# A change to a kernel

A Trainium2 kernel in Tile. Each change is traced through the code before it is run; then its result is given, and at the end why.

## The reference

~~~python
import math
import jax, jax.numpy as jnp
from jax import lax
import numpy as np
D_MODEL = 2048
BATCH = 1
SEQ = 2048
DEPTH = 1
D_MIX = D_MODEL
C_CONV = D_MIX // 2
HEAD_DIM = 64
N_HEADS = (D_MIX - C_CONV) // HEAD_DIM
N_KV = 2
GROUP = N_HEADS // N_KV
ATTN_W = N_HEADS * HEAD_DIM
KV_W = N_KV * HEAD_DIM
CONV_WIDTH = 31
WINDOW = 128
BLOCK = 128
LN_EPS = 1e-5
NEG_INF = -1e30
DEEPNORM_ALPHA = (2 * DEPTH) ** 0.25
DEEPNORM_BETA = (8 * DEPTH) ** -0.25
SPLIT_SIZES = (C_CONV, C_CONV, C_CONV, ATTN_W, KV_W, KV_W, ATTN_W)
D_IN = sum(SPLIT_SIZES)
SPLIT_POINTS = tuple(int(p) for p in np.cumsum(SPLIT_SIZES)[:-1])
kernel_name = "hybrid_conformer_conv_swa_sink_deepnorm"
def layer_norm(x, g, b):
    xf = x.astype(jnp.float32)
    mu = jnp.mean(xf, axis=-1, keepdims=True)
    var = jnp.mean(jnp.square(xf - mu), axis=-1, keepdims=True)
    y = (xf - mu) * lax.rsqrt(var + LN_EPS)
    return (y * g.astype(jnp.float32) + b.astype(jnp.float32)).astype(x.dtype)
def conformer_conv_branch(u_val, u_glu, conv_w, conv_b, ln_g, ln_b):
    h = u_val * jax.nn.sigmoid(u_glu)
    h = lax.conv_general_dilated(
        h, conv_w[:, None, :].astype(h.dtype), window_strides=(1,),
        padding=[(CONV_WIDTH - 1, 0)],
        dimension_numbers=("NWC", "WIO", "NWC"),
        feature_group_count=C_CONV) + conv_b
    h = layer_norm(h, ln_g, ln_b)
    return jax.nn.silu(h)
def swa_sink_attention(q, k, v, sinks):
    B, S, _ = q.shape
    nb = S // BLOCK
    q = q.reshape(B, nb, BLOCK, N_KV, GROUP, HEAD_DIM)
    k = k.reshape(B, nb, BLOCK, N_KV, HEAD_DIM)
    v = v.reshape(B, nb, BLOCK, N_KV, HEAD_DIM)
    pad = ((0, 0), (1, 0), (0, 0), (0, 0), (0, 0))
    kk = jnp.concatenate([jnp.pad(k, pad)[:, :-1], k], axis=2)
    vv = jnp.concatenate([jnp.pad(v, pad)[:, :-1], v], axis=2)
    scale = HEAD_DIM ** -0.5
    scores = jnp.einsum("bnqkgd,bnskd->bnkgqs", q, kk).astype(jnp.float32) * scale
    qi = jnp.arange(BLOCK)[:, None]
    si = jnp.arange(2 * BLOCK)[None, :]
    diff = qi + BLOCK - si
    band = (diff >= 0) & (diff < WINDOW)
    blk = jnp.arange(nb)[:, None, None]
    valid = band[None] & ((blk > 0) | (si >= BLOCK)[None])
    scores = jnp.where(valid[None, :, None, None], scores, NEG_INF)
    sink = sinks.astype(jnp.float32).reshape(1, 1, N_KV, GROUP, 1, 1)
    m = jnp.maximum(jnp.max(scores, axis=-1, keepdims=True), sink)
    p = jnp.exp(scores - m)
    denom = jnp.sum(p, axis=-1, keepdims=True) + jnp.exp(sink - m)
    probs = (p / denom).astype(vv.dtype)
    out = jnp.einsum("bnkgqs,bnskd->bnqkgd", probs, vv)
    return out.reshape(B, S, ATTN_W)
def hybrid_layer(x, w_in, b_in, conv_w, conv_b, conv_ln_g, conv_ln_b, sinks,
                 w_out, b_out, ln_g, ln_b):
    proj = jnp.einsum("bsd,de->bse", x, w_in) + b_in
    c_val, c_glu, c_gate, q, k, v, a_gate = jnp.split(proj, SPLIT_POINTS, axis=-1)
    y_conv = conformer_conv_branch(c_val, c_glu, conv_w, conv_b, conv_ln_g, conv_ln_b)
    y_conv = y_conv * jax.nn.silu(c_gate)
    y_attn = swa_sink_attention(q, k, v, sinks) * jax.nn.silu(a_gate)
    y = jnp.concatenate([y_conv, y_attn], axis=-1)
    y = jnp.einsum("bse,ed->bsd", y, w_out) + b_out
    return layer_norm(DEEPNORM_ALPHA * x + y, ln_g, ln_b)
def setup_inputs(seed: int = 0) -> dict:
    key = jax.random.key(seed)
    ks = jax.random.split(key, 12)
    f32 = jnp.float32
    x = jax.random.normal(ks[0], (BATCH, SEQ, D_MODEL), f32)
    w_in = jax.random.normal(ks[1], (DEPTH, D_MODEL, D_IN), f32) * D_MODEL ** -0.5
    b_in = jax.random.normal(ks[2], (DEPTH, D_IN), f32) * 0.02
    conv_w = jax.random.normal(ks[3], (DEPTH, CONV_WIDTH, C_CONV), f32) * CONV_WIDTH ** -0.5
    conv_b = jax.random.normal(ks[4], (DEPTH, C_CONV), f32) * 0.02
    conv_ln_g = 1.0 + 0.1 * jax.random.normal(ks[5], (DEPTH, C_CONV), f32)
    conv_ln_b = 0.02 * jax.random.normal(ks[6], (DEPTH, C_CONV), f32)
    sinks = 0.5 * jax.random.normal(ks[7], (DEPTH, N_HEADS), f32)
    w_out = (jax.random.normal(ks[8], (DEPTH, D_MIX, D_MODEL), f32)
             * D_MIX ** -0.5 * DEEPNORM_BETA)
    b_out = jax.random.normal(ks[9], (DEPTH, D_MODEL), f32) * 0.02
    ln_g = 1.0 + 0.1 * jax.random.normal(ks[10], (DEPTH, D_MODEL), f32)
    ln_b = 0.02 * jax.random.normal(ks[11], (DEPTH, D_MODEL), f32)
    return {"x": x, "w_in": w_in, "b_in": b_in, "conv_w": conv_w, "conv_b": conv_b,
            "conv_ln_g": conv_ln_g, "conv_ln_b": conv_ln_b, "sinks": sinks,
            "w_out": w_out, "b_out": b_out, "ln_g": ln_g, "ln_b": ln_b}
def reference(x, w_in, b_in, conv_w, conv_b, conv_ln_g, conv_ln_b, sinks,
              w_out, b_out, ln_g, ln_b):
    h = x
    for l in range(DEPTH):
        h = hybrid_layer(h, w_in[l], b_in[l], conv_w[l], conv_b[l], conv_ln_g[l],
                         conv_ln_b[l], sinks[l], w_out[l], b_out[l], ln_g[l], ln_b[l])
    return h
_drawn_inputs = setup_inputs
def setup_inputs(seed=0):
    import zlib
    import numpy as np
    out = dict(_drawn_inputs(seed))
    spreads = {}
    factors = {'b_in': 8.0,
     'conv_b': 8.0,
     'conv_ln_g': 3.658,
     'conv_ln_b': 8.0,
     'sinks': 8.0,
     'b_out': 3.325,
     'ln_b': 2.926}
    for name, (base, spread) in spreads.items():
        noise = np.random.default_rng([zlib.crc32(name.encode()), seed]).standard_normal(out[name].shape)
        drawn = base * np.exp(spread * noise) if base else spread * noise
        out[name] = __import__('jax').numpy.asarray(drawn.astype(out[name].dtype))
    for name, factor in factors.items():
        out[name] = (out[name] * factor).astype(out[name].dtype)
    return out
~~~

## The kernel

This version passes the check below. Parts that the changes do not touch are left out, as marked.

~~~python
from collections import deque
import concourse.bass as bass
import concourse.tile as tile
from concourse import mybir
from concourse.masks import make_identity, make_lower_triangular, make_upper_triangular
from concourse._compat import with_exitstack
F32 = mybir.dt.float32
F32R = mybir.dt.float32r
I32 = mybir.dt.int32
U32 = mybir.dt.uint32
AF = mybir.ActivationFunctionType
ALU = mybir.AluOpType
AX = mybir.AxisListType
P = 128
S = 2048
D = 2048
CC = 1024
NH = 16
HD = 64
TAPS = 31
EPS = 1e-5
ALPHA = 2.0 ** 0.25
NEG = -1e30
SC = 512
NCH = S // SC
# ... lines 26 to 41 stand in the diff
    nc = tc.nc
    V, A, G, T = nc.vector, nc.scalar, nc.gpsimd, nc.tensor
    ORDER = col_tiles()
    const = ctx.enter_context(tc.tile_pool(name="const", bufs=1))
    slots = ctx.enter_context(tc.tile_pool(name="slots", bufs=NSLOT))
    wraw = ctx.enter_context(tc.tile_pool(name="wraw", bufs=3))
    wspl = ctx.enter_context(tc.tile_pool(name="wspl", bufs=3))
    hpool = ctx.enter_context(tc.tile_pool(name="hpool", bufs=3))
    small = ctx.enter_context(tc.tile_pool(name="small", bufs=4))
    dram = ctx.enter_context(tc.tile_pool(name="dram", bufs=1, space=bass.MemoryType.DRAM))
# ... lines 52 to 54 left out
    ps_pt = ctx.enter_context(tc.tile_pool(name="ps_pt", bufs=1, space=bass.MemoryType.PSUM))
    ps_pv = ctx.enter_context(tc.tile_pool(name="ps_pv", bufs=1, space=bass.MemoryType.PSUM))
    queue = []
    def dma(out, in_):
        if queue:
            with tc.issue_after(queue.pop()):
                queue.append(nc.sync.dma_start(out=out, in_=in_).ins)
        else:
            queue.append(nc.sync.dma_start(out=out, in_=in_).ins)
    def slot(name, dt=F32):
        return slots.tile([P, 512], dt, tag="slot", name=name)
    def acc_bank(name):
        return ps_acc.tile([P, 512], F32, tag="acc", name=name)
    def cv_bank(name):
        return ps_cv.tile([P, 512], F32, tag="cv", name=name)
    def left_banks(name):
        return [f(f"{name}_{i}") for i, f in enumerate((acc_bank, acc_bank, cv_bank, cv_bank))]
    def score_banks(name):
        sc = ps_sc.tile([P, 2, 512], F32, tag="sc", name=f"{name}_s")
        return [sc[:, 0, :], sc[:, 1, :]]
    def right_banks(name):
        return score_banks(name) + [ps_pt.tile([P, 512], F32, tag="pt", name=f"{name}_t"),
                                    ps_pv.tile([P, 512], F32, tag="pv", name=f"{name}_v")]
    cst = const.tile([P, NCONST], F32, name="cst")
# ... lines 79 to 81 left out
    make_upper_triangular(nc, m_le, val=1.0, diag=True)
    m_gt = const.tile([P, P], F32, name="m_gt")
    make_lower_triangular(nc, m_gt, val=1.0, diag=False)
    m_jgt = const.tile([P, P], F32, name="m_jgt")
    make_upper_triangular(nc, m_jgt, val=1.0, diag=False)
    ones = const.tile([P, P], F32R, name="ones")
# ... lines 88 to 95 stand in the diff
        G.memset(t[:, 4 * P:5 * P].bitcast(F32), 0.0)
    for t in kl:
        G.memset(t.bitcast(F32), 0.0)
    vt = const.tile([P, 5, 2, P], F32R, name="vt")
    G.memset(vt.bitcast(F32), 0.0)
    def bc(t):
# ... lines 102 to 104 left out
    def copy(dst, src):
        A.activation(out=dst, in_=src, func=AF.Copy)
    def lo_part(eng, dst, src, hi):
        eng.tensor_tensor(out=dst, in0=src, in1=hi.bitcast(F32), op=ALU.subtract)
    def rsqrt_steps(v, y, tmp):
        st = [
            lambda: V.tensor_scalar(out=tmp.bitcast(I32), in0=v.bitcast(I32), scalar1=1, scalar2=None,
                                    op0=ALU.logical_shift_right),
            lambda: V.tensor_scalar(out=y.bitcast(I32), in0=tmp.bitcast(I32), scalar1=-1, scalar2=1597463007,
                                    op0=ALU.mult, op1=ALU.add),
        ]
        for _ in range(3):
            st += [
                lambda: V.tensor_tensor(out=tmp, in0=v, in1=y, op=ALU.mult),
                lambda: V.tensor_tensor(out=tmp, in0=tmp, in1=y, op=ALU.mult),
                lambda: V.tensor_scalar(out=tmp, in0=tmp, scalar1=-0.5, scalar2=1.5, op0=ALU.mult, op1=ALU.add),
                lambda: V.tensor_tensor(out=y, in0=y, in1=tmp, op=ALU.mult),
            ]
        return st
    def half_silu_parts(src, scale, bias, name):
        u, t = slot(name + "u"), slot(name + "t")
        A.activation(out=u, in_=src, func=AF.Identity, scale=scale, bias=bias)
        A.activation(out=t, in_=src, func=AF.Tanh, scale=scale, bias=bias)
        return u, t
    def silu_mul(dst, u, t):
        V.scalar_tensor_tensor(out=dst, in0=t, scalar=1.0, in1=u, op0=ALU.add, op1=ALU.mult)
    xraw = {}
    xs = {}
# ... lines 133 to 146 stand in the diff
        dma(out=cst, in_=consts)
        V.tensor_scalar(out=half[:, 0:42], in0=cst[:, O_BIN:O_BIN + 42], scalar1=0.5, scalar2=None, op0=ALU.mult)
        V.tensor_scalar(out=half[:, 42:58], in0=cst[:, O_CG:O_CG + 16], scalar1=0.5, scalar2=None, op0=ALU.mult)
        V.tensor_scalar(out=nsink, in0=cst[:, O_SK:O_SK + 16], scalar1=-1.0, scalar2=None, op0=ALU.mult)
    def load_x(c, k):
        t = xraw[c, k] = slot(f"xr{c}_{k}")
        dma(out=t, in_=xT[c, k])
    def split_x(c, k):
        t = xraw.pop((c, k))
        hi, lo = slot(f"xh{c}_{k}", F32R), slot(f"xl{c}_{k}", F32R)
# ... lines 157 to 193 stand in the diff
        lo_part(V, lo, src, hi)
    def mean_bcast(key, name):
        hi, lo = st.pop(key)
        ps = cv_bank(name)
        T.matmul(ps, ones, hi, start=True, stop=False)
        T.matmul(ps, ones, lo, start=False, stop=True)
        return ps
    def conv_mean(c):
        ps = mean_bcast("csplit", f"mu{c}")
        mu = slot(f"mus{c}")
# ... lines 204 to 210 stand in the diff
                if j == 0:
                    st["vsum"] = q
                else:
                    s = slot(f"vsum{c}_{j}")
                    G.tensor_tensor(out=s, in0=st["vsum"], in1=q, op=ALU.add)
# ... lines 216 to 238 stand in the diff
            for i in range(2):
                qs = st["q", 2 * r + i][kv]
                o = sc[:, kv * 2 + i, :]
                T.matmul(o, qs[:, b * P:(b + 1) * P], ks[kv][:, b * P:b * P + 256], start=True, stop=False)
                T.matmul(o, qs[:, b * P:(b + 1) * P], kl[kv][:, b * P:b * P + 256], start=False, stop=True)
        pr = slot(f"pr{c}_{r}_{b}")
        p3 = pr.rearrange("p (u j) -> p u j", u=4)
# ... lines 246 to 250 left out
        sm = small.tile([P, 5, 4], F32, tag="sm", name=f"sm{c}_{r}_{b}")
        V.tensor_reduce(out=sm[:, 0, :], in_=p3, op=ALU.max, axis=AX.X)
        V.scalar_tensor_tensor(out=sm[:, 1, :], in0=sm[:, 0, :], scalar=-(HD ** -0.5), in1=nsink[:, 4 * r:4 * r + 4],
                               op0=ALU.mult, op1=ALU.min)
        V.tensor_tensor(out=sm[:, 2, :], in0=sm[:, 1, :], in1=cst[:, O_SK + 4 * r:O_SK + 4 * r + 4], op=ALU.add)
        for u in range(4):
            A.activation(out=p3[:, u, :], in_=p3[:, u, :], func=AF.Exp, scale=HD ** -0.5, bias=sm[:, 1, u:u + 1],
                         accum_out=sm[:, 3, u:u + 1])
# ... lines 259 to 265 stand in the diff
        pt = ps_pt.tile([P, 4, P], F32, tag="pt", name=f"pt{c}_{r}_{b}")
        for u in range(4):
            T.transpose(out=pt[:, u, :], in_=pr[:, u * P:(u + 1) * P], identity=ident)
        res = []
        for n, m in (("c", m_le), ("u", m_gt)):
            raw = slot(f"pm{n}{c}_{r}_{b}")
            hi, lo = slot(f"ph{n}{c}_{r}_{b}", F32R), slot(f"pl{n}{c}_{r}_{b}", F32R)
# ... lines 273 to 277 left out
    def att_values(c, r, b):
        res = st.pop(("pm", r, b))
        pv = ps_pv.tile([P, 2, 256], F32, tag="pv", name=f"pv{c}_{r}_{b}")
        for kv in range(2):
            mv = slice(kv * 256, kv * 256 + 256)
            mm = []
            for n, (hi, lo) in enumerate(res):
                v = vt[:, b + 1 - n]
                mm.append((pv[:, kv, :], v[:, kv, :], hi[:, mv]))
                mm.append((pv[0:HD, kv, :], v[:, kv, 0:HD], lo[:, mv]))
            mm = [mm[0], mm[1], mm[3], mm[2]]
# ... lines 289 to 307 stand in the diff
            u = st["u"] = slot(f"gu{c}_{j}")
            A.activation(out=u, in_=ps, func=AF.Identity, scale=0.5, bias=bh)
# ... lines 310 to 320 stand in the diff
            for kv in range(2):
                rows = slice(kv * HD, (kv + 1) * HD)
                for dst in (rows, slice((1 - kv) * HD, (2 - kv) * HD)):
                    A.activation(out=ks[kv][dst, P:5 * P], in_=ps[rows], func=AF.Identity, bias=b1[rows])
                V.scalar_tensor_tensor(out=kl[kv][rows, P:5 * P], in0=ps[rows], scalar=b1[rows],
                                       in1=ks[kv][rows, P:5 * P].bitcast(F32), op0=ALU.add, op1=ALU.subtract)
        elif kind == "q":
            st["q", j] = [slot(f"q{kv}_{c}_{j}", F32R) for kv in range(2)]
            for kv in range(2):
                qs = st["q", j][kv]
                rows, other = slice(kv * HD, (kv + 1) * HD), slice((1 - kv) * HD, (2 - kv) * HD)
                A.activation(out=qs[rows], in_=ps[rows], func=AF.Identity, bias=b1[rows])
                V.scalar_tensor_tensor(out=qs[other], in0=ps[rows], scalar=b1[rows], in1=qs[rows].bitcast(F32),
                                       op0=ALU.add, op1=ALU.subtract)
        elif kind == "v":
            raw = slot(f"vraw{c}")
            A.activation(out=raw, in_=ps, func=AF.Identity, bias=b1)
            copy(vt[:, 0], vt[:, 4].bitcast(F32))
            pt = ps_pt.tile([P, 4, P], F32, tag="pt", name=f"vT{c}")
            for b in range(NB):
                T.transpose(out=pt[:, b, :], in_=raw[:, b * P:(b + 1) * P], identity=ident)
            for kv in range(2):
                src = pt[:, :, kv * HD:(kv + 1) * HD]
# ... lines 344 to 353 stand in the diff
        return t
    def load_xn(c, s, d):
        t = st["zx", c, s, d] = slot(f"xn{c}_{s}_{d}")
        r = c * SC + s * P
        dma(out=t, in_=x[r:r + P, d * 512:(d + 1) * 512])
    def scale_xn(c, s, d, bo):
        t = st["zx", c, s, d]
        V.scalar_tensor_tensor(out=t, in0=t, scalar=ALPHA, in1=bo, op0=ALU.mult, op1=ALU.add)
# ... lines 362 to 365 left out
        V.bn_stats(out=st["bn", c, s][:, d, :], in_=z)
# ... lines 367 to 373 left out
    def add(a, b):
        V.tensor_tensor(out=a, in0=a, in1=b, op=ALU.add)
    def evac_out(blk, i, dp, tp):
        ps = st["banks", dp][tp]
# ... lines 378 to 393 left out
        elif i == 4:
            add(st["zx", *c21], ps)
            z_done(*c21)
        elif i == 5:
            add(st["zx", *c12], ps)
            add(st["zx", *c22], ps)
# ... lines 400 to 458 stand in the diff
        w = small.tile([P, 4, 4], F32, tag="w", name=f"w{c}_{ss[0]}")
        for k, s in enumerate(ss):
            V.bn_aggr(out=mv[:, k, :], in_=st["bn", c, s])
        V.tensor_scalar(out=w[:, 0, 0:n], in0=mv[:, 0:n, 1], scalar1=EPS, scalar2=None, op0=ALU.add)
        for f in rsqrt_steps(w[:, 0, 0:n], w[:, 1, 0:n], w[:, 2, 0:n]):
            f()
# ... lines 465 to 471 left out
        V.scalar_tensor_tensor(out=z, in0=z, scalar=mean, in1=st["g", d], op0=ALU.subtract, op1=ALU.mult)
        V.scalar_tensor_tensor(out=z, in0=z, scalar=rstd, in1=st["b", d], op0=ALU.mult, op1=ALU.add)
    def store(c, s, d):
        r = c * SC + s * P
        dma(out=out[r:r + P, d * 512:(d + 1) * 512], in_=st.pop(("z", c, s, d)))
    def out_norm(c):
        units = [(d, s) for d in range(4) for s in range(4)]
        def first():
            norm_small(c, range(4))
            load_gb(c, 0)
            for d, s in units[:2]:
                load_z(c, s, d)
        def fin(n):
            def f():
                if n + 2 < 16:
                    d, s = units[n + 2]
                    load_z(c, s, d)
                if n < 16:
                    d, s = units[n]
                    if s == 0 and d < 3:
                        load_gb(c, d + 1)
                    norm_unit(c, s, d)
                if n >= 2:
                    d, s = units[n - 2]
# ... lines 496 to 511 stand in the diff
        whole = slice(0, 1024)
        if s[0] == "first":
            return [(whole, w_first[s[2]])]
        if s[0] == "in":
# ... lines 516 to 527 stand in the diff
        t = raws[n] = wraw.tile([P, 1024], F32, tag="raw", name=f"wr{n}")
        for cols, src in w_src(n):
            for i in range(parts):
                w = slice(i * 1024 // parts, (i + 1) * 1024 // parts) if parts > 1 else cols
# ... lines 532 to 541 stand in the diff
            dma(out=t.bitcast(F32), in_=lo_src(n))
    def split_w(n, parts=1):
        if n > TAIL or n in splits:
            return
        t = raws[n]
        hi = wspl.tile([P, 1024], F32R, tag="wh", name=f"wh{n}")
        lo = los[n] if has_lo(n) else wspl.tile([P, 1024], F32R, tag="wl", name=f"wl{n}")
# ... lines 549 to 554 left out
        splits[n] = ((hi[:, 0:512], hi[:, 512:1024]), (lo[:, 0:512], lo[:, 512:1024]))
    def tail_w(n):
        raw, hi, lo = ([slot(f"w{x}{n}_{i}", F32 if x == "r" else F32R) for i in range(2)] for x in "rhl")
        src = w_src(n)[0][1]
# ... lines 559 to 563 left out
        splits[n] = (hi, lo)
        def split():
            for r, h, l in zip(raw, hi, lo):
                copy(h, r)
                if not has_lo(n):
                    lo_part(G, l, r, h)
        st["tailw", n] = split
    att = {}
    def at(n, *what):
# ... lines 573 to 620 stand in the diff
        v, y, tmp, nmu = (w[:, k:k + 1] for k in range(4))
        mean = mv[:, 0:1]
        V.bn_aggr(out=mv, in_=st["bn", c, s])
        V.tensor_scalar(out=v, in0=mv[:, 1:2], scalar1=EPS, scalar2=None, op0=ALU.add)
        V.tensor_scalar(out=nmu, in0=mean, scalar1=-1.0, scalar2=None, op0=ALU.mult)
        for f in rsqrt_steps(v, y, tmp)[:2]:
# ... lines 627 to 631 left out
        V.scalar_tensor_tensor(out=tmp, in0=v, scalar=y, in1=y, op0=ALU.mult, op1=ALU.mult)
        V.tensor_scalar(out=nmu, in0=tmp, scalar1=0.375, scalar2=-1.25, op0=ALU.mult, op1=ALU.add)
        V.tensor_scalar(out=tmp, in0=tmp, scalar1=nmu, scalar2=1.875, op0=ALU.mult, op1=ALU.add)
        V.tensor_tensor(out=y, in0=y, in1=tmp, op=ALU.mult)
        V.scalar_tensor_tensor(out=tmp, in0=v, scalar=y, in1=y, op0=ALU.mult, op1=ALU.mult)
        V.tensor_scalar(out=tmp, in0=tmp, scalar1=-0.5, scalar2=1.5, op0=ALU.mult, op1=ALU.add)
        V.tensor_tensor(out=y, in0=y, in1=tmp, op=ALU.mult)
# ... lines 639 to 642 left out
        A.activation(out=z[3], in_=z[3], func=AF.Identity, scale=y)
        G.tensor_tensor(out=z[3], in0=z[3], in1=st["b", 3], op=ALU.add)
# ... lines 645 to 649 left out
    load_x(0, 1)
    list(w0)
    load_x(0, 2)
    load_x(0, 3)
    list(load_w(1))
    load_consts()
# ... lines 656 to 661 stand in the diff
        c = s[1]
        for when, f in later:
            if when <= n:
                f()
        later[:] = [x for x in later if x[0] > n]
        if c == 0 and s[0] == "first":
# ... lines 668 to 688 left out
        if s[0] in ("first", "last"):
            p = s[2]
            hi, lo = splits[n]
# ... lines 692 to 695 left out
            for t in range(4):
                for kk in range(2):
                    k = 2 * p + kk
                    xh, xl = xs[c, k]
                    if s[0] == "first":
                        h, l = (w[kk][:, t * P:(t + 1) * P] for w in (hi, lo))
                    else:
                        h, l = (w[t // 2][:, t % 2 * 256 + kk * P:t % 2 * 256 + kk * P + P] for w in (hi, lo))
                    mm3(st["acc"][t], h, l, xh, xl, k == 0, k == KT - 1)
            if p == 7 and s[0] == "first":
                for t in (2, 3, 1, 0):
# ... lines 707 to 716 stand in the diff
            if hf == 0:
                ps = acc_bank(f"in{c}_{t}")
            for k in range(8):
                xh, xl = xs[c, hf * 8 + k]
                cols = slice(k % 4 * P, (k % 4 + 1) * P)
# ... lines 722 to 730 stand in the diff
                if p == 0:
                    st["bo", d] = bcast_row(b_out, dp + d, f"bo{blk}_{i}_{dp}_{d}")
                else:
                    scale_xn(2 * blk + h, p - 1, dp + d, st["bo", d])
                load_xn(2 * blk + h, p, dp + d)
# ... lines 736 to 738 left out
            for f, *args in late:
                f(*args)
            late = []
            if p == 3 and not tail:
                late = [(scale_xn, 2 * blk + h, 3, dp + d, st["bo", d]) for h, d in NEW.get(i, ())]
# ... lines 744 to 756 stand in the diff
                st["tailw", n + 4]()
                if n == TAIL - 1:
# ... lines 759 to 765 stand in the diff
                    evac_out(blk, i, dp, tp)
                    tail_norm(3, tp)
        if n < TAIL:
            raws.pop(n, None)
            splits.pop(n, None)
            los.pop(n, None)
# ... lines 772 to 781 stand in the diff
def _layout(i):
    import numpy as np
    x = i["x"][0]
    xT = x.T.reshape(KT, P, NCH, SC).transpose(2, 0, 1, 3)
    def head_pair(base, j):
        return list(range(base + 64 * j, base + 64 * j + 64)) + list(range(base + 64 * (j + 8), base + 64 * (j + 8) + 64))
    start = {"cval": 0, "cglu": 1024, "cgate": 2048, "k": 4096, "v": 4224}
    cols = []
    for kind, j in col_tiles():
        if kind in ("q", "ag"):
# ... lines 792 to 794 left out
    cols = np.array(cols)
    w = i["w_in"][0][:, cols]
    w_first = w[:, :4 * P].reshape(8, 2, P, 4, P).transpose(0, 2, 1, 3, 4).reshape(8, P, 1024)
    w_in = w[:, 4 * P:].reshape(2, 8, P, 38, P).transpose(3, 0, 2, 1, 4).reshape(38, 2, P, 1024)
    rows = []
    for j in range(8):
        rows += head_pair(CC, j)
    rows = np.array(rows + list(range(CC)))
    w_out = i["w_out"][0][rows].reshape(8, 2, P, 4, 512).transpose(3, 0, 2, 1, 4).reshape(4, 8, P, 1024)
    sinks = i["sinks"][0]
    order = [2 * r + p + 8 * kv for r in range(4) for kv in range(2) for p in range(2)]
# ... lines 806 to 811 left out
        np.broadcast_to(sinks[order], (P, NH))], axis=1)
# ... lines 813 to 822 left out
    arrays, args = {}, []
# ... lines 824 to 832 left out
~~~

## The check

Each version is built for the chip and then run in the instruction-level simulator with its race detector on. The run must end, and the outputs must be finite and agree with the reference within bounds. A version can fail by a data race, a semaphore race, a deadlock, NaN or inf, wrong values, a read of memory that it has not written, or a refusal by the build. The simulator fills memory that was never written with NaN and refuses most reads of bytes that still belong to an earlier tile. Tile gives a tile its slot at its first write; tiles of one tag take their slots in the order in which the code first writes them, while other ready work may be reordered; a deadlock over slots is found when the kernel is built.

## Change 1, to the kernel above

~~~diff
--- before.py
+++ after.py
@@ -26,16 +26,15 @@
 NB = SC // P
 KT = D // P
 NSLOT = 69
-PRODS = (1, 2, 6, 5, 3, 7, 4)
+PRODS = {"gate": (1, 2, 5, 6, 3, 7, 4), "out": (1, 2, 6, 5, 3, 7, 4)}
 O_BIN, O_CW, O_CB, O_CG, O_CBE, O_SK = 0, 42, 42 + 248, 298, 306, 314
 NCONST = 330
 def col_tiles():
     order = [("k", 0), ("v", 0), ("cval", 0), ("cglu", 0)]
-    for r, convs in enumerate(((1, 2), (3,), (4, 5), (6, 7))):
-        order += [("ag", 2 * r), ("ag", 2 * r + 1), ("q", 2 * r), ("q", 2 * r + 1)]
-        for j in convs:
-            order += [("cval", j), ("cglu", j)]
-    order += [("cgate", j) for j in range(8)]
+    order += [("q", j) for j in range(4)] + [("cval", 1), ("cglu", 1)] + [("q", j) for j in range(4, 8)]
+    for j in range(2, 8):
+        order += [("cval", j), ("cglu", j)]
+    order += [("ag", j) for j in range(8)] + [("cgate", j) for j in range(8)]
     return order
 @with_exitstack
 def hybrid_layer_kernel(ctx, tc, x, xT, w_first, w_in, w_out, consts, b_out, ln_g, ln_b, out):
@@ -88,8 +87,6 @@
     G.memset(ones.bitcast(F32), 1.0 / CC)
     negc = const.tile([P, 1], F32, name="negc")
     G.memset(negc, NEG)
-    carry = const.tile([P, 8, 30], F32, name="carry")
-    G.memset(carry, 0.0)
     ks = [const.tile([P, 5 * P], F32R, name=f"ks{kv}") for kv in range(2)]
     kl = [const.tile([P, 5 * P], F32R, name=f"kl{kv}") for kv in range(2)]
     for t in ks:
@@ -133,14 +130,16 @@
     yr = {}
     yraw = {}
     yc = {}
-    bg = deque()
+    tq = deque()
+    cq = deque()
     later = []
     st = {}
     def run_bg(n):
-        for _ in range(min(n, len(bg))):
-            bg.popleft()()
-    def run_all():
-        run_bg(len(bg))
+        for _ in range(n):
+            if tq:
+                tq.popleft()()
+            else:
+                next(convs)
     half = const.tile([P, 42 + 16], F32, name="half")
     nsink = const.tile([P, 16], F32, name="nsink")
     def load_consts():
@@ -157,37 +156,44 @@
         copy(hi, t)
         lo_part(V, lo, t, hi)
         xs[c, k] = (hi, lo)
-    def conv_steps(c, j, h):
-        def wt(t):
-            return cst[:, O_CW + j * TAPS + t:O_CW + j * TAPS + t + 1]
-        r = {}
-        def first():
-            r[0] = cv_bank(f"cv0_{c}_{j}")
-            V.tensor_scalar(out=r[0], in0=h[:, 0:SC], scalar1=wt(0), scalar2=cst[:, O_CB + j:O_CB + j + 1],
-                            op0=ALU.mult, op1=ALU.add)
-        def second():
-            r[1] = cv_bank(f"cv1_{c}_{j}")
-            V.tensor_scalar(out=r[1], in0=h[:, 1:1 + SC], scalar1=wt(1), scalar2=None, op0=ALU.mult)
-        def tap(t):
-            def f():
-                a = r[t % 2]
-                o = a
-                if t == TAPS - 2:
-                    o = r["tmp"] = slot(f"cvt_{c}_{j}")
-                V.scalar_tensor_tensor(out=o, in0=h[:, t:t + SC], scalar=wt(t), in1=a, op0=ALU.mult, op1=ALU.add)
-            return f
-        def last():
-            a = st["conv", j] = slot(f"conv{c}_{j}")
-            V.tensor_tensor(out=a, in0=r["tmp"], in1=r[0], op=ALU.add)
-            if j == 0:
-                st["csum"] = a
-            else:
+    hd = [dram.tile([P, 30 + S], F32, tag=f"hd{j}", name=f"hd{j}") for j in range(8)]
+    def load_h(c, j):
+        h = hpool.tile([P, SC + 30], F32, tag="h", name=f"h{c}_{j}")
+        dma(out=h, in_=hd[j][:, c * SC:c * SC + SC + 30])
+        return h
+    def conv_pump():
+        ahead = None
+        while True:
+            if not (ahead or cq):
+                yield
+                continue
+            if not ahead:
+                ahead = (*cq[0], load_h(*cq.popleft()))
+                n = st["n"]
+                while st["n"] < n + 2:
+                    yield
+            c, j, h = ahead
+            ahead = (*cq[0], load_h(*cq.popleft())) if cq else None
+            acc = cv_bank(f"cv{c}_{j}")
+            a = st["conv", c, j] = slot(f"conv{c}_{j}")
+            for t in range(TAPS):
+                w, x_ = cst[:, O_CW + j * TAPS + t:O_CW + j * TAPS + t + 1], h[:, t:t + SC]
+                if t == 0:
+                    V.tensor_scalar(out=acc, in0=x_, scalar1=w, scalar2=cst[:, O_CB + j:O_CB + j + 1],
+                                    op0=ALU.mult, op1=ALU.add)
+                else:
+                    V.scalar_tensor_tensor(out=a if t == TAPS - 1 else acc, in0=x_, scalar=w, in1=acc,
+                                           op0=ALU.mult, op1=ALU.add)
+                yield
+            if j:
                 s = slot(f"csum{c}_{j}")
                 G.tensor_tensor(out=s, in0=st["csum"], in1=a, op=ALU.add)
-                st["csum"] = s
+                a = s
+            st["csum"] = a
             if j == 7:
-                split_sum("csplit", st["csum"], f"cs{c}")
-        return [first, second] + [tap(t) for t in range(2, TAPS)] + [last]
+                split_sum("csplit", a, f"cs{c}")
+                later.append((st["n"] + 3, lambda c=c: conv_mean(c)))
+    convs = conv_pump()
     def split_sum(key, src, name):
         hi, lo = st[key] = slot(name + "h", F32R), slot(name + "l", F32R)
         copy(hi, src)
@@ -204,7 +210,7 @@
         copy(mu, ps)
         def sub(j):
             def f():
-                a = st["conv", j]
+                a = st["conv", c, j]
                 V.tensor_tensor(out=a, in0=a, in1=mu, op=ALU.subtract)
                 q = slot(f"sq{c}_{j}")
                 A.activation(out=q, in_=a, func=AF.Square)
@@ -216,23 +222,23 @@
                     st["vsum"] = s
                 if j == 7:
                     split_sum("vsplit", st["vsum"], f"vs{c}")
+                    later.append((st["n"] + 3, lambda: conv_var(c)))
             return f
-        bg.extend(sub(j) for j in range(8))
+        tq.extend(sub(j) for j in range(8))
     def conv_var(c):
         ps = mean_bcast("vsplit", f"var{c}")
         v, y, tmp = slot(f"v{c}"), slot(f"rstd{c}"), slot(f"nt{c}")
         V.tensor_scalar(out=v, in0=ps, scalar1=EPS, scalar2=None, op0=ALU.add)
-        bg.extend(rsqrt_steps(v, y, tmp))
+        tq.extend(rsqrt_steps(v, y, tmp))
         def fin(j):
             def f():
-                a = st["conv", j]
+                a = st.pop(("conv", c, j))
                 V.tensor_tensor(out=a, in0=a, in1=y, op=ALU.mult)
                 u, t = half_silu_parts(a, half[:, 42 + j:43 + j], half[:, 50 + j:51 + j], f"cn{c}_{j}")
                 silu_mul(u, u, t)
-                V.tensor_tensor(out=u, in0=u, in1=st["gate", j], op=ALU.mult)
-                store_y(c, 8 + j, u)
+                store_later(od[c, 8 + j], u, 3)
             return f
-        st["fins"] = [fin(j) for j in range(8)]
+        tq.extend(fin(j) for j in range(8))
     def att_scores(c, r, b):
         sc = ps_sc.tile([P, 4, 256], F32, tag="sc", name=f"sc{c}_{r}_{b}")
         for kv in range(2):
@@ -259,7 +265,8 @@
         A.activation(out=sm[:, 4, :], in_=sm[:, 2, :], func=AF.Exp)
         V.tensor_tensor(out=sm[:, 3, :], in0=sm[:, 3, :], in1=sm[:, 4, :], op=ALU.add)
         V.reciprocal(out=sm[:, 0, :], in_=sm[:, 3, :])
-        V.tensor_tensor(out=p3, in0=p3, in1=sm[:, 0, :].unsqueeze(2).broadcast_to([P, 4, P]), op=ALU.mult)
+        for u in range(4):
+            A.activation(out=p3[:, u, :], in_=p3[:, u, :], func=AF.Copy, scale=sm[:, 0, u:u + 1])
         st["p", r, b] = pr
     def att_transpose(c, r, b):
         pr = st.pop(("p", r, b))
@@ -289,19 +296,20 @@
             for n, (o, l, m) in enumerate(mm):
                 T.matmul(o, l, m, start=(n == 0), stop=(n == len(mm) - 1))
         o = small.tile([P, 2, P], F32, tag="o", name=f"o{c}_{r}_{b}")
-        of = o.rearrange("p i q -> p (i q)")
         cols = slice(b * P, (b + 1) * P)
+        if b == 0:
+            for i in range(2):
+                yr[c, 2 * r + i] = slot(f"ya{c}_{2 * r + i}")
         for kv in range(2):
             rows, other = slice(kv * HD, (kv + 1) * HD), slice((1 - kv) * HD, (2 - kv) * HD)
-            copy(of[rows], pv[other, kv, :])
-            V.tensor_tensor(out=of[rows], in0=of[rows], in1=pv[rows, kv, :], op=ALU.add)
-        for i in range(2):
-            e = 2 * r + i
-            if b == 0:
-                yr[c, e] = slot(f"ya{c}_{e}")
-            V.tensor_tensor(out=yr[c, e][:, cols], in0=o[:, i, :], in1=st["ag", e][:, cols], op=ALU.mult)
-            if b == NB - 1:
-                store_y(c, e, yr.pop((c, e)))
+            copy(o[rows].rearrange("p i q -> p (i q)"), pv[other, kv, :])
+            for i in range(2):
+                V.tensor_tensor(out=yr[c, 2 * r + i][rows, cols], in0=o[rows, i, :],
+                                in1=pv[rows, kv, i * P:i * P + P], op=ALU.add)
+        if b == NB - 1:
+            for i in range(2):
+                e = 2 * r + i
+                store_later(od[c, e], yr.pop((c, e)), 3)
     def evac_in(c, t, kind, j, ps):
         b1, bh = bin_col(t), half[:, t:t + 1]
         if kind == "cval":
@@ -310,11 +318,10 @@
         elif kind == "cglu":
             g = slot(f"gt{c}_{j}")
             A.activation(out=g, in_=ps, func=AF.Tanh, scale=0.5, bias=bh)
-            h = hpool.tile([P, SC + 30], F32, tag="h", name=f"h{c}_{j}")
-            G.tensor_copy(out=h[:, 0:30], in_=carry[:, j, :])
-            silu_mul(h[:, 30:30 + SC], st["u"], g)
-            G.tensor_copy(out=carry[:, j, :], in_=h[:, SC:SC + 30])
-            bg.extend(conv_steps(c, j, h))
+            u = st["u"]
+            silu_mul(u, u, g)
+            store_later(hd[j][:, 30 + c * SC:30 + c * SC + SC], u)
+            later.append((st["n"] + 3, lambda: cq.append((c, j))))
         elif kind == "k":
             for t in (*ks, *kl):
                 copy(t[:, 0:P], t[:, 4 * P:5 * P].bitcast(F32))
@@ -344,10 +351,6 @@
                 hi, lo = vt[:, 1:5, kv, 0:HD], vt[:, 1:5, kv, HD:P]
                 copy(hi, src)
                 V.tensor_tensor(out=lo, in0=src, in1=hi.bitcast(F32), op=ALU.subtract)
-        else:
-            u, g = half_silu_parts(ps, 0.5, bh, f"{kind}{c}_{j}")
-            silu_mul(u, u, g)
-            st["ag" if kind == "ag" else "gate", j] = u
     def bcast_row(src, d, name):
         t = slot(name)
         dma(out=t, in_=src[d * 512:(d + 1) * 512].partition_broadcast(P))
@@ -400,59 +403,106 @@
         else:
             add(st["zx", *c12], ps)
             z_done(*c12)
+    def evac_gate(blk, i, dp, tp, ps):
+        j = dp * 4 + tp
+        if i in (1, 5):
+            t = st["U" if i == 1 else "W", j] = slot(f"g{i}_{blk}_{j}")
+            copy(t, ps)
+            return
+        u = st["U", j]
+        if i in (2, 3):
+            z = slot(f"g{i}_{blk}_{j}")
+            V.tensor_tensor(out=z, in0=u, in1=ps, op=ALU.add)
+            if i == 3:
+                add(z, st["W", j])
+            gate_done(2 * blk, 8 * (i == 3) + j, z)
+            return
+        add(u, ps)
+        if i == 7:
+            w = st.pop(("W", j))
+            add(w, u)
+            gate_done(2 * blk + 1, 8 + j, w)
+        elif i == 4:
+            gate_done(2 * blk + 1, j, st.pop(("U", j)))
+    def gate_done(c, e, z):
+        bh = half[:, 26 + e:27 + e]
+        t, o = slot(f"gt{c}_{e}"), slot(f"go{c}_{e}")
+        A.activation(out=t, in_=z, func=AF.Tanh, scale=0.5, bias=bh)
+        A.activation(out=z, in_=z, func=AF.Identity, scale=0.5, bias=bh)
+        dma(out=o, in_=od[c, e])
+        def f():
+            silu_mul(z, z, t)
+            V.tensor_tensor(out=z, in0=z, in1=o, op=ALU.mult)
+            store_y(c, e, z)
+        later.append((st["n"] + 1, f))
     NEW = {1: ((0, 0),), 6: ((0, 2),), 5: ((1, 2),), 7: ((1, 0),)}
     yd = {(c, e): dram.tile([P, 512], F32, tag=f"y{c}_{e}", name=f"yd{c}_{e}") for c in range(NCH) for e in range(16)}
+    od = {(c, e): dram.tile([P, 512], F32, tag=f"o{c}_{e}", name=f"od{c}_{e}") for c in range(NCH) for e in range(16)}
     zd = {}
     def store_later(dst, src, wait=2):
         later.append((st["n"] + wait, lambda: dma(out=dst, in_=src)))
     def store_y(c, e, t):
         store_later(yd[c, e], t, 3)
-    TAKES = {1: ((0, 0),), 2: ((0, 8),), 6: ((1, 0), (1, 8), (0, 0)), 7: ((0, 0), (1, 0)), 4: ((1, 8),),
-             5: ((1, 0), (1, 8)), 3: ((0, 8), (0, 0))}
-    def load_y(blk, i, k):
-        r = yraw[blk, i, k] = []
-        for h, e in TAKES[i]:
-            t = slot(f"yr{blk}_{i}_{k}_{len(r)}")
-            dma(out=t, in_=yd[2 * blk + h, e + k])
+    TAKES = {"out": {1: ((0, 0),), 2: ((0, 8),), 6: ((1, 0), (1, 8), (0, 0)), 7: ((0, 0), (1, 0)), 4: ((1, 8),),
+                     5: ((1, 0), (1, 8)), 3: ((0, 8), (0, 0))},
+             "gate": {1: ((0, 0),), 2: ((0, 8),), 5: ((1, 0), (1, 8)), 6: ((0, 0),), 3: ((0, 8),),
+                      7: ((0, 0), (1, 0)), 4: ((1, 8),)}}
+    OPS = {"out": {6: (ALU.add, ALU.subtract), 7: (ALU.subtract,), 5: (ALU.add,), 3: (ALU.add, ALU.subtract)},
+           "gate": {5: (ALU.add,), 6: (ALU.subtract,), 3: (ALU.subtract,), 7: (ALU.subtract,)}}
+    def load_y(what, blk, i, k):
+        r = yraw[what, blk, i, k] = []
+        for h, e in TAKES[what][i]:
+            t = slot(f"yr{what}{blk}_{i}_{k}_{len(r)}")
+            dma(out=t, in_=yd[2 * blk + h, e + k] if what == "out" else xT[2 * blk + h, e + k])
             r.append(t)
-    def gen_y(blk, i, k):
-        t, *more = yraw.pop((blk, i, k))
-        ops = {6: (ALU.add, ALU.subtract), 7: (ALU.subtract,), 5: (ALU.add,), 3: (ALU.add, ALU.subtract)}.get(i, ())
+    def gen_y(what, blk, i, k):
+        t, *more = yraw.pop((what, blk, i, k))
         if i == 3:
             more.append(st.pop(("S", k)))
-        for op, b in zip(ops, more):
+        if what == "gate" and i == 6:
+            t, more = st["S", k], [t]
+        for op, b in zip(OPS[what].get(i, ()), more):
             V.tensor_tensor(out=t, in0=t, in1=b, op=op)
         if i == 5:
             st["S", k] = t
-        hi, lo = yc[blk, i, k] = slot(f"yh{blk}_{i}_{k}", F32R), slot(f"yl{blk}_{i}_{k}", F32R)
+        hi, lo = yc[what, blk, i, k] = [slot(f"y{x}{what}{blk}_{i}_{k}", F32R) for x in "hl"]
         copy(hi, t)
         lo_part(V, lo, t, hi)
-    pieces = [(dp, p) for dp in range(2) for p in range(4)]
-    tsum = {(i, *q): dram.tile([P, 1024], F32, tag=f"T{i}_{q}", name=f"T{i}_{q[0]}_{q[1]}")
+    pieces = [(what, dp, p) for what in ("gate", "out") for dp in range(2) for p in range(4)]
+    tsum = {(i, *q): dram.tile([P, 1024], F32, tag=f"T{i}_{q}", name=f"T{i}_{q[0]}{q[1]}_{q[2]}")
             for i in (5, 6, 7, 4) for q in pieces}
-    olo = {(i, *q): dram.tile([P, 1024], F32, tag=f"O{i}_{q}", name=f"O{i}_{q[0]}_{q[1]}")
-           for i in range(1, 8) for q in pieces if q[1] % 2 == 0}
-    wlo = [dram.tile([P, 1024], F32, tag=f"wlo{n}", name=f"wlo{n}") for n in range(84)]
-    def tsum_load(dp, p, kk):
+    olo = {(i, *q): dram.tile([P, 1024], F32, tag=f"O{i}_{q}", name=f"O{i}_{q[0]}{q[1]}_{q[2]}")
+           for i in range(1, 8) for q in pieces if q[2] % 2 == 0}
+    wlo = [dram.tile([P, 1024], F32, tag=f"wlo{n}", name=f"wlo{n}") for n in range(52)]
+    def quarter(what, dp, p, a, b):
+        if what == "out":
+            return [(slice(0, 1024), w_out[dp + 2 * b, p + 4 * a])]
+        return [(slice(t * 256, t * 256 + 256), w_in[22 + 8 * b + 4 * dp + t, a][:, p * 256:p * 256 + 256])
+                for t in range(4)]
+    def tsum_load(what, dp, p, kk):
         w = slice(kk * 512, kk * 512 + 512)
-        b = st["tb", dp, p, kk] = [slot(f"tb{dp}_{p}_{kk}_{n}") for n in range(4)]
-        for t, (d, q) in zip(b, ((dp, p), (dp + 2, p), (dp, 4 + p), (dp + 2, 4 + p))):
-            dma(out=t, in_=w_out[d, q][:, w])
-    def tsum_part(dp, p, kk, i):
+        b = st["tb", what, dp, p, kk] = [slot(f"tb{what}{dp}_{p}_{kk}_{n}") for n in range(4)]
+        for t, (u, v) in zip(b, ((0, 0), (0, 1), (1, 0), (1, 1))):
+            for cols, src in quarter(what, dp, p, u, v):
+                if what == "out":
+                    dma(out=t, in_=src[:, w])
+                elif w.start <= cols.start < w.stop:
+                    dma(out=t[:, cols.start - w.start:cols.stop - w.start], in_=src)
+    def tsum_part(what, dp, p, kk, i):
         w = slice(kk * 512, kk * 512 + 512)
-        b11, b12, b21, b22 = st["tb", dp, p, kk]
+        b11, b12, b21, b22 = st["tb", what, dp, p, kk]
         t = {1: b11, 2: b21, 3: b22, 5: b11, 7: b12, 6: b22, 4: b21}[i]
         ab = {5: (b12, b11), 7: (b22, b12), 6: (b22, b11), 4: (b21, b22)}.get(i)
         if ab:
             G.tensor_tensor(out=t, in0=ab[0], in1=ab[1], op=ALU.subtract)
-            store_later(tsum[i, dp, p][:, w], t, 4)
+            store_later(tsum[i, what, dp, p][:, w], t, 4)
         if p % 2 == 0:
-            hi, lo = slot(f"th{dp}_{p}_{kk}_{i}", F32R), slot(f"tl{dp}_{p}_{kk}_{i}", F32R)
+            hi, lo = slot(f"th{what}{dp}_{p}_{kk}_{i}", F32R), slot(f"tl{what}{dp}_{p}_{kk}_{i}", F32R)
             copy(hi, t)
             lo_part(G, lo, t, hi)
-            store_later(olo[i, dp, p][:, w], lo.bitcast(F32), 4)
+            store_later(olo[i, what, dp, p][:, w], lo.bitcast(F32), 4)
         if i == 4:
-            st.pop(("tb", dp, p, kk))
+            st.pop(("tb", what, dp, p, kk))
     def norm_small(c, ss):
         n = len(ss)
         mv = small.tile([P, 4, 2], F32, tag="mv", name=f"mv{c}_{ss[0]}")
@@ -496,16 +546,17 @@
                     store(c, s, d)
             return f
         return [first] + [fin(n) for n in range(18)]
-    PER = 84
+    PER = 52
     steps = []
     for c in range(NCH):
         steps += [("first", c, p) for p in range(8)]
-        steps += [("in", c, t, *ORDER[t], hf) for t in range(4, 38) for hf in range(2)]
+        steps += [("in", c, t, *ORDER[t], hf) for t in range(4, 22) for hf in range(2)]
         steps += [("last", c, p) for p in range(8)]
     OUT0 = len(steps)
-    prods = [(blk, i) for blk in range(2) for i in PRODS]
-    steps += [("out", blk, i, dp, p) for blk, i in prods for dp in range(2) for p in range(4)]
+    prods = [(what, blk, i) for what in ("gate", "out") for blk in range(2) for i in PRODS[what]]
+    steps += [(*q, dp, p) for q in prods for dp in range(2) for p in range(4)]
     TAIL = len(steps) - 4
+    strassen = ("gate", "out")
     raws, splits, los = {}, {}, {}
     def w_src(n):
         s = steps[n]
@@ -516,12 +567,12 @@
             return [(whole, w_in[s[2] - 4, s[5]])]
         if s[0] == "last":
             p = s[2]
-            return [(slice(t * 256, t * 256 + 256), w_in[34 + t, p // 4][:, p % 4 * 256:p % 4 * 256 + 256])
+            return [(slice(t * 256, t * 256 + 256), w_in[18 + t, p // 4][:, p % 4 * 256:p % 4 * 256 + 256])
                     for t in range(4)]
-        _, _, i, dp, p = s
+        what, _, i, dp, p = s
         if i in (1, 2, 3):
-            return [(whole, w_out[dp + (2 if i == 3 else 0), p + (0 if i == 1 else 4)])]
-        return [(whole, tsum[i, dp, p])]
+            return quarter(what, dp, p, i != 1, i == 3)
+        return [(whole, tsum[i, what, dp, p])]
     def load_w(n, parts=1):
         if n >= len(steps) or n in raws or n > TAIL:
             return
@@ -532,10 +583,10 @@
                 dma(out=t[:, w], in_=src[:, w] if parts > 1 else src)
                 yield
     def has_lo(n):
-        return n >= PER and (steps[n][0] != "out" or steps[n][4] % 2 == 0)
+        return n >= PER and (steps[n][0] not in strassen or steps[n][4] % 2 == 0)
     def lo_src(n):
         s = steps[n]
-        return olo[s[2:]] if s[0] == "out" else wlo[n % PER]
+        return olo[s[2], s[0], s[3], s[4]] if s[0] in strassen else wlo[n % PER]
     def load_lo(n):
         if PER <= n <= TAIL and n not in los and has_lo(n):
             t = los[n] = wspl.tile([P, 1024], F32R, tag="wl", name=f"wl{n}")
@@ -573,48 +624,56 @@
         att.setdefault(n, []).append(what)
     for c in range(NCH):
         base = c * PER
-        for r in range(4):
-            t0 = base + 2 * ORDER.index(("q", 2 * r + 1)) + 3
-            gap = (4, 3, 4, 2)[r]
-            for b in range(NB):
-                for k, f in enumerate((att_scores, att_transpose, att_values)):
-                    at(t0 + gap * b + (0, 3, 6)[k], f, c, r, b)
-        at(base + 76, run_all)
-        at(base + 78, conv_mean, c)
-        at(base + 80, run_all)
-        at(base + 82, conv_var, c)
+        for m in range(16):
+            for k, f in enumerate((att_scores, att_transpose, att_values)):
+                at(base + 13 + 3 * m // 2 + (0, 3, 6)[k], f, c, m // 4, m % 4)
         for p in range(8):
             for k in (2 * p, 2 * p + 1):
                 if c + 1 < NCH:
-                    at(base + 77 + p, load_x, c + 1, k)
-                    at(base + 78 + p, split_x, c + 1, k)
+                    at(base + 45 + p, load_x, c + 1, k)
+                    at(base + 46 + p, split_x, c + 1, k)
                 elif p < 4:
-                    at(base + 78 + p, load_y, 0, PRODS[0], k)
-                    at(base + 79 + p, gen_y, 0, PRODS[0], k)
-    for j in range(16):
-        job = (j // 8, j // 2 % 4, j % 2)
-        n = PER + 10 + 14 * j
+                    at(base + 46 + p, load_y, *prods[0], k)
+                    at(base + 47 + p, gen_y, *prods[0], k)
+    for j in range(32):
+        job = (("gate", "out")[j // 16], j // 8 % 2, j // 2 % 4, j % 2)
+        n = 10 + 6 * j
         at(n, tsum_load, *job)
         for k, i in enumerate((1, 2, 3, 5, 7, 6, 4)):
-            at(n + 3 + k, tsum_part, *job, i)
-    for m, (blk, i) in enumerate(prods[1:]):
+            at(n + 2 + k // 2, tsum_part, *job, i)
+    for m, q in enumerate(prods[1:]):
         for k in range(8):
-            at(OUT0 + 8 * m + k - (k > 0), load_y, blk, i, k)
-            at(OUT0 + 8 * m + k, gen_y, blk, i, k)
+            at(OUT0 + 8 * m + k - (k > 0), load_y, *q, k)
+            at(OUT0 + 8 * m + k, gen_y, *q, k)
     ps = None
     def mm3(o, lh, ll, mh, ml, start, stop):
         T.matmul(o, lh, mh, start=start, stop=False)
         T.matmul(o, lh, ml, start=False, stop=False)
         T.matmul(o, ll, mh, start=False, stop=stop)
     def out_mm(n, tps):
-        _, blk, i, dp, p = steps[n]
+        what, blk, i, dp, p = steps[n]
         hi, lo = splits[n]
         for kk in range(2):
-            yh, yl = yc[blk, i, 2 * p + kk]
+            yh, yl = yc[what, blk, i, 2 * p + kk]
             for tp in tps:
                 cols = slice(tp * P, (tp + 1) * P)
                 mm3(st["banks", dp][tp], yh[:, cols], yl[:, cols], hi[kk], lo[kk],
                     p == 0 and kk == 0, p == 3 and kk == 1)
+    def gate_mm(n, tps):
+        what, blk, i, dp, p = steps[n]
+        for tp in tps:
+            for kk in range(2):
+                yh, yl = yc[what, blk, i, 2 * p + kk]
+                h, l = (w[tp // 2][:, tp % 2 * 256 + kk * P:tp % 2 * 256 + kk * P + P] for w in splits[n])
+                mm3(st["banks", dp][tp], h, l, yh, yl, p == 0 and kk == 0, p == 3 and kk == 1)
+    def gate_banks(name):
+        n = st["turn"] = (st.get("turn", -1) + 1) % 3
+        def side(k):
+            return (score_banks(f"{name}{k}") if k == 0 else
+                    [ps_pt.tile([P, 512], F32, tag="pt", name=f"{name}_t"),
+                     ps_pv.tile([P, 512], F32, tag="pv", name=f"{name}_v")] if k == 1 else
+                    [acc_bank(f"{name}_{i}") for i in range(2)])
+        return side((0, 2, 1)[n]) + side((1, 0, 2)[n])
     def tail_norm(c, s):
         mv = small.tile([P, 2], F32, tag="tmv", name=f"tmv{s}")
         w = small.tile([P, 4], F32, tag="tw", name=f"tw{s}")
@@ -656,6 +715,10 @@
     split_x(0, 0)
     split_w(0, 2)
     split_x(0, 1)
+    zero = small.tile([P, 30], F32, tag="zero", name="zero", bufs=1)
+    G.memset(zero, 0.0)
+    for j in range(8):
+        dma(out=hd[j][:, 0:30], in_=zero)
     late = []
     for n, s in enumerate(steps):
         st["n"] = n
@@ -707,10 +770,8 @@
                     evac_in(c, t, *ORDER[t], st["acc"][t])
             elif p == 7:
                 for t in range(4):
-                    evac_in(c, 38 + t, *ORDER[38 + t], st["acc"][t])
-                run_all()
-                bg.extend(st["fins"])
-            run_bg(2)
+                    evac_in(c, 22 + t, *ORDER[22 + t], st["acc"][t])
+            run_bg(5)
         elif s[0] == "in":
             _, c, t, kind, j, hf = s
             hi, lo = splits[n]
@@ -722,9 +783,24 @@
                 mm3(ps, hi[k // 4][:, cols], lo[k // 4][:, cols], xh, xl, hf == 0 and k == 0, hf == 1 and k == 7)
             if hf == 1:
                 evac_in(c, t, kind, j, ps)
-            run_bg(5)
+            run_bg(4 if 13 <= n % PER < 42 else 5)
+        elif s[0] == "gate":
+            _, blk, i, dp, p = s
+            if p == 0:
+                st["banks", dp] = gate_banks(f"gate{blk}_{i}_{dp}")
+            gate_mm(n, range(4))
+            for f, *args in late:
+                f(*args)
+            late = []
+            if p == 3:
+                for tp in range(2):
+                    evac_gate(blk, i, dp, tp, st["banks", dp][tp])
+                late = [(evac_gate, blk, i, dp, tp, st["banks", dp][tp]) for tp in (2, 3)]
+            run_bg(3 + n % 2)
         else:
             _, blk, i, dp, p = s
+            if i == 1 and dp == 0 and p == 0 and blk == 0:
+                assert not cq and not tq
             if p == 0:
                 st["banks", dp] = (left_banks if dp else right_banks)(f"out{blk}_{i}_{dp}")
             for h, d in NEW.get(i, ()):
@@ -744,13 +820,13 @@
                 late += [(evac_out, blk, i, dp, tp) for tp in range(4)]
             if dp == 0 and p == 0:
                 if i == 7:
-                    bg.extend(out_norm(2 * blk))
+                    tq.extend(out_norm(2 * blk))
                 elif i == 1 and blk == 1:
-                    bg.extend(out_norm(1))
+                    tq.extend(out_norm(1))
             if i == 4 and dp == 0:
                 for q in range(2):
                     add(st["zx", 2 * blk + 1, p, q], st.pop(("U", q, p)))
-            run_bg(3 if blk == 1 and i == 4 or len(bg) > 20 else 1)
+            run_bg(3 if blk == 1 and i == 4 or len(tq) > 20 else 1)
             if TAIL - 6 <= n < TAIL - 3:
                 tail_w(n + 7)
             if TAIL - 3 <= n < TAIL:
@@ -759,7 +835,7 @@
                     for d in range(4):
                         load_gb(3, d)
             if n == len(steps) - 1:
-                run_all()
+                run_bg(len(tq))
                 for tp in range(4):
                     for m in range(TAIL, TAIL + 4):
                         out_mm(m, (tp,))
@@ -772,10 +848,10 @@
             if s[0] == "last":
                 for kk in range(2):
                     xs.pop((c, 2 * s[2] + kk))
-            elif s[0] == "out" and dp:
+            elif s[0] in strassen and dp:
                 for kk in range(2):
-                    yc.pop((blk, i, 2 * p + kk))
-    run_bg(len(bg))
+                    yc.pop((s[0], blk, i, 2 * p + kk))
+    run_bg(len(tq))
     for _, f in later:
         f()
 _ARRAYS = ["x", "xT", "w_first", "w_in", "w_out", "consts", "b_out", "ln_g", "ln_b"]
~~~

### Trace

1. Hunks in order.
 - PRODS becomes a dict; `col_tiles` puts q/cval/cglu first, then ag, then cgate.
 - `carry` goes.
 - `bg` splits into `tq` plus generator `convs`.
 - The conv reads h from DRAM `hd` through `hpool`, with one `cv` bank per channel tile.
 - Softmax scaling moves to ACT; the attention result goes to DRAM `od`.
 - `evac_gate`/`gate_done` compute the gates by 7-product Strassen.
 - `load_y`, `gen_y`, `tsum`, `olo` take a `what` key; PER is 52.
 - The attention, tsum and generator schedules move.
 - `gate_banks` rotates sc, pt+pv, acc.
 - `zero` fills `hd[:, 0:30]`.
 - The main loop gains a gate branch and an assert.

2. Column indices. ORDER: k0, v1, cval0 2, cglu0 3, q0-3 at 4-7, cval1/cglu1 8/9, q4-7 10-13, conv 2..7 at 14..25, ag 26-33, cgate 34-41. "first" takes 0-3, "in" takes 4-21 (`w_in[t-4]`, 0-17), "last" 22-25 (`w_in[18 + t]`). `quarter` reads `w_in[22 + 8 * b + 4 * dp + t, a]`, 22-37: ag for b=0, cgate for b=1. `half[:, 26 + e]` is the matching bias. Steps per chunk: 8+36+8 = 52 = PER. Closed.

3. Is attention fed in time? q_j is evacuated at 9, 11, 13, 15, 21, 23, 25, 27. `base + 13 + 3*m//2`: r=0 starts at 13 (q0,q1 at 9,11), r=1 at 19 (13,15), r=2 at 25 (21,23), r=3 at 31 (25,27). The last values step is 13+22+6 = 41, before the next chunk's k and v evacuation at 59. No q is read early.

4. `hd` data. cglu at step n: `store_later(hd...)` at n+2, `cq.append` at n+3, so `load_h` is emitted after its store. Columns c*512..c*512+541 are the 30 previous values and 512 current; for c=0 the first 30 come from `dma(out=hd[j][:, 0:30], in_=zero)`, emitted before the loop. The largest end is 1536+542 = 2078 = 30+S. `(*cq[0], load_h(*cq.popleft()))` unpacks before popping. `hpool` holds at most the current and the ahead tile of its 3. Every byte is written under that name first.

5. Does the pump finish before `od[c, 8+j]` is read and before `assert not cq and not tq`? Calls per chunk: 13*5 + 29*4 + 10*5 = 231. Tiles become available at 10, 22, 34, 38, 42, 46, 54, 54.
 - conv0 runs 12-19, conv1 24-31, conv2 36-43.
 - conv3 loads at 43 and starts at 45; from there the queue never starves.
 - Remaining conv calls: 29*31 = 899, plus 30 `tq` entries (8+14+8) for each of chunks 0-2: 989.
 - Available: 35 to step 51, 693 to step 207, leaving 261. Gate steps give 3 and 4 alternately: 37 pairs = 259 through 281, then two calls at 282.
 - The third call at 282 makes `split_sum`; `conv_mean` at 285, subs 285-287, `conv_var` at 290, rsqrt 290-293, fins 294-296, stores 297-299.
 The first read of `od[3, 8..9]` is blk 1, i=7, product index 12: steps 304.., evacuation at 307. Eight steps of margin. Chunk 2 is read at 299 (i=3) and its fins lie before 220. Blk 0 reads chunk 0 at 243 and chunk 1 at 251. The assert at 320 sees both queues empty.

6. Strassen algebra for gates. Tb: 5 gives B12-B11, 7 gives B22-B12, 6 gives B22-(B12-B11), 4 gives B21 minus that, in the order (1,2,3,5,7,6,4), each in place after its operands were used. Left side: 5: A21+A22 stored as S; 6: S-A11 (`t, more = st["S", k], [t]`); 3: A12-S; 7: A11-A21; 4: A22.
 Evacuation: U=P1; i=2 gives C11=P1+P2; W=P5; i=6 U+=P6; i=3 C12=U+P3+W; i=7 U+=P7, C22=W+U; i=4 C21=U+P4. These are the Winograd sums. PRODS["gate"] places 5 before 6, as S needs. Layout: `gate_mm` takes `w[tp // 2]` at `tp % 2 * 256 + kk * P`, the t-kk layout `quarter` writes. Values agree.

7. Keys. `olo[s[2], s[0], s[3], s[4]]` is (i, what, dp, p), as `olo` is built. tsum jobs run 10+6j, j=31 at 196, last part 201, stores 205, before the gate's weights at 208; gate jobs (j<16) end near 109. `yd` for out blk 0 is written by step about 270, first loaded at 312; chunk 3's last, evacuated at 320, is stored at 324, before blk 1 at 376. Closed.

8. PSUM rotation. Turn 0 sc | pt,pv; turn 1 acc | sc; turn 2 pt,pv | acc. The second half is evacuated late, in the next group's first step: turn 0 leaves pt,pv while turn 1 uses acc,sc; turn 1 leaves sc while turn 2 uses pt,pv,acc; turn 2 leaves acc while turn 0 uses sc,pt,pv. No clash. There are 28 groups, so the last is turn 0 and leaves pt,pv late into step 320, where `right_banks` asks for sc, pt, pv. Can that cycle? The late evacuation is `add(u, ps)` on an existing tile and depends only on finished matmuls, so it is ready whichever side of `out_mm` the left-out lines put it. The new pt write merely waits.
 During projections `cv` holds one conv accumulator and one mean, two banks as the old two-accumulator conv used. The st["acc"] allocation is left out.

9. Operand legality. `V.scalar_tensor_tensor` reads h from SBUF and acc from PSUM, one PSUM input; the Trainium skill's PSUM page says a second PSUM input would read as zeros, and none of the new ops has two. `evac_gate` adds have at most one each. Gpsimd gets SBUF only. ACT Copy with a per-partition scale is an ACTIVATE scale operand, which the ScalarE page of the Trainium skill allows as a [128,1] pointer. Fine.

10. Slots (69). Is there a point where live tiles wait on unallocated ones? DMAs are chained by `issue_after`, so delayed stores hold tiles behind blocked loads.
 - Near step 136: xs 32, conv 8, csum 2, q 4, yr 3, u 2, lo about 6, tb 4 plus 4 new: about 65. Attention pr/pm tiles add about 11 in program order, though their transposes and matmuls are ready and can drain ahead.
 - Near 290: y 22, S 5, U 8, W 8, conv 8, rsqrt 3, raw 2: about 56.
 - Near 299: y 24, U 8, W 8, conv outputs up to 8, z/t/o 6-12: about 60-66.
 Near the limit but not shown above it; this is the open risk, since prefetch depth and some lines are left out.

11. SBUF falls by 960 bytes of `carry` and gains one 128-byte tile. Loop end: `run_bg(len(tq))` drains the norms; on an empty `tq`, `next(convs)` just yields.

12. Weighing: no fault was established. The riskiest new access is the read of `od[3, 8+j]` at step 307, closed by `store_later(od[c, 8 + j], u, 3)` run from 297. The remaining doubt is a slot deadlock at build. The forecast is a pass.

Verdict before the run: it passes the check (chance of passing: 74 in 100).

### Result

The version passed the check. It also gave the right result on a Trainium2 chip.

## Why change 1 passed

A near version produced NaN or inf:

~~~text
NonfiniteError: od3_8_253 has 65536 nan elements, 100%
~~~

From that version to this one:

~~~diff
--- before.py
+++ after.py
@@ -797,5 +797,5 @@
                     evac_gate(blk, i, dp, tp, st["banks", dp][tp])
                 late = [(evac_gate, blk, i, dp, tp, st["banks", dp][tp]) for tp in (2, 3)]
-            run_bg(3)
+            run_bg(3 + n % 2)
         else:
             _, blk, i, dp, p = s
~~~

The place that broke in the near version is `dma(out=o, in_=od[c, e])` in `gate_done`, whose data the paced pump produces. The rule comes from the code: steps emit instructions in order, so the `store_later(od[c, 8 + j], u, 3)` must be emitted before that load.

At step 208 the pump still owes 261 calls. With `run_bg(3 + n % 2)` the conv ends in step 282. `conv_mean` then runs at 285, `conv_var` at 290 and the fins at 294 to 296, so the stores come at 297 to 299. The second gate block's i=7 product covers steps 304 to 311 and first loads `od[3, 8]` at 307.

With `run_bg(3)` the 261 calls last through 294. Conv ends at 295, `conv_mean` comes at 298, `conv_var` at 303 and the first fin in 307. Its store is emitted at 310, three steps after the load. The DRAM tile is then read before anything is written to it. The message names that tile, `od3_8_253`, with 65536 NaN elements, which is 128 by 512, the whole tile. Only the `run_bg` line differs. The near version on a chip: not run.

The trace in hindsight. The forecast was right. Step 5 decided it: its 231 calls per chunk, 989 owed, 261 left, finish in 282, stores 297 to 299 and load at 307 all recount.

Step 7 is loose in "before blk 1 at 376": that output product starts at 376, but its `load_y` begins at `OUT0 + 8 * 20`, step 368, and chunk 3 is first loaded for i=6 at `OUT0 + 8 * 22`, step 384. The store at 324 precedes both.

Step 10 is false in its sum near 299: the tiles it lists there add up to 54 to 60, not 60 to 66. It rested on a guess at live slots and left-out lines; the pass settles that the build found no slot deadlock. Step 8 rested on left-out lines for the `st["acc"]` banks and the late evacuation; the simulator and chip runs ended with right results.

To carry over. When a producer is moved into a paced background queue and its result passes through DRAM, count the calls owed against the calls granted per step, add the fixed `later` delays, and compare the step that emits the last store with the step that emits the first load.
